# A change to a kernel

A Trainium2 kernel in raw Bass. Each change is traced through the code before it is run; then its result is given, and at the end why.

## The inputs

From the reference program:

~~~python
D_MODEL = 2048
BATCH = 1
SEQ = 256
DEPTH = 1
CHUNK = 64
N_MEM = 256
NORM_EPS = 1e-6
NEG_INF = -1e30
A_HEADS = 8
A_HEAD_DIM = 128
A_WIDTH = A_HEADS * A_HEAD_DIM
A_LEFT_CHUNKS = 8
A_BAND = (A_LEFT_CHUNKS + 1) * CHUNK
REL_CLIP = 128
B_HEADS = 16
B_HEAD_DIM = 64
B_WIDTH = B_HEADS * B_HEAD_DIM
DECAY_LORA = 64
ICLR_LORA = 64
GN_EPS = 64e-5
C_HEADS = 4
C_HEAD_DIM = 256
C_WIDTH = C_HEADS * C_HEAD_DIM
IN_SPLITS = (A_WIDTH,) * 4 + (B_WIDTH,) * 4 + (DECAY_LORA, ICLR_LORA) + (C_WIDTH,) * 2 + (D_MODEL,) * 3
IN_COLS = sum(IN_SPLITS)
BRANCH_WIDTH = D_MODEL // 2
N_BRANCH = 3
ATTN_HEAD_DIM = 128
ATTN_HEADS = BRANCH_WIDTH // ATTN_HEAD_DIM
ATTN_WIDTH = ATTN_HEADS * ATTN_HEAD_DIM
MOBA_BLOCK = 256
MOBA_TOPK = 3
QUERY_CHUNK = 64
GLA_HEADS = 4
GLA_VAL_DIM = BRANCH_WIDTH // GLA_HEADS
GLA_KEY_DIM = GLA_VAL_DIM // 2
GLA_KEY_WIDTH = GLA_HEADS * GLA_KEY_DIM
GLA_VAL_WIDTH = GLA_HEADS * GLA_VAL_DIM
GLA_GATE_RANK = 16
GLA_GATE_TAU = 16.0
GLA_CHUNK = 64
def setup_inputs(seed=0):
    out = dict(first_inputs(seed))
    for name, value in second_inputs(seed + 1).items():
        if name != "x":
            out[name + "_2"] = value
    return out
def setup_inputs(seed=0):
    import zlib
    import numpy as np
    out = dict(_drawn_inputs(seed))
    spreads = {}
    factors = {'a_q_g': 8.0,
     'a_k_g': 7.344,
     'b_mu_w': 29.662,
     'b_k_k': 62.408,
     'b_ln_b': 6.51,
     'mem_norm_g': 8.0,
     'c_q_g': 8.0,
     'c_k_g': 8.0,
     'gla_b_2': 8.0,
     'gla_norm_w_2': 23.996,
     'norm2_w_2': 4.585,
     'final_norm_w_2': 8.481,
     'a_rel_bias': 3.554,
     'b_k_a': 3.817}
    for name, (base, spread) in spreads.items():
        noise = np.random.default_rng([zlib.crc32(name.encode()), seed]).standard_normal(out[name].shape)
        drawn = base * np.exp(spread * noise) if base else spread * noise
        out[name] = jnp.asarray(drawn.astype(out[name].dtype))
    for name, factor in factors.items():
        out[name] = (out[name] * factor).astype(out[name].dtype)
    return out
~~~

## The kernel

This version passes the check below. Parts that the changes do not touch are left out, as marked.

~~~python
from collections import Counter, namedtuple
from contextlib import ExitStack
import numpy as np
import concourse.bass as bass
from concourse import mybir
ALU = mybir.AluOpType
ACT = mybir.ActivationFunctionType
F32 = mybir.dt.float32
F32R = mybir.dt.float32r
U8 = mybir.dt.uint8
AX = mybir.AxisListType.X
P = 128
T = 256
D = 2048
KD = D // P
# ... lines 16 to 21 left out
UNIT = 1024
RING = 4
LEAD = 3
# ... lines 25 to 33 left out
KINDS = {"wide": (2, 4), "rows": (2, 4), "pair": (2, 4), "trio": (2, 3), "narrow": (4, 1)}
DMAS = {"wide": 1, "rows": 1, "pair": 2, "trio": 2, "narrow": 1}
def plan_stream():
    blocks, phases = [], {}
# ... lines 38 to 77 left out
    units, first = [], []
    for m, b in enumerate(blocks):
        first.append(len(units))
        units.extend((m, u) for u in range(b.kt // KINDS[b.kind][0]))
# ... lines 82 to 90 left out
CROSS = {"norm_g": 0, "merged": 4, "norm1_w_2": 8, "merged_2": 12, "norm2_w_2": 16, "ffn": 20}
def build(nc, dram, out):
    blocks, phases, units, first = plan_stream()
    n_units = len(units)
    landed = []
# ... lines 96 to 99 left out
    with ExitStack() as ctx:
        sem_of = {}
        def sem(name):
            if name not in sem_of:
                sem_of[name] = ctx.enter_context(nc.semaphore(name))
            return sem_of[name]
        def sb(name, shape, dt=F32, where=ctx):
            return where.enter_context(nc.sbuf_tensor(name, shape, dt))
        w_raw = sb("w_raw", [P, RING, UNIT])
        w_hi = sb("w_hi", [P, RING, UNIT], F32R)
        w_lo = sb("w_lo", [P, RING, UNIT], F32R)
        xr = sb("xr", [P, 2, D])
        gain = sb("gain", [P, D])
        stat = sb("stat", [P, 16])
        h_hi = sb("h_hi", [P, KD, T], F32R)
        h_lo = sb("h_lo", [P, KD, T], F32R)
# ... lines 116 to 128 left out
        small = sb("small", [P, 32])
# ... lines 130 to 139 left out
        f_t = sb("f_t", [P, 2, UNIT])
        rel = nc.dram_tensor("rel_scratch", (8, 384), F32, kind="Internal")
        def unit_size(n):
            k, tiles = KINDS[blocks[units[n][0]].kind]
            return k * tiles * P
        def area(kb, *shape):
            at, size = int(kb * 256), int(np.prod(shape))
            assert at + size <= ARENA, (kb, shape)
            v = arena[:, at:at + size]
            if len(shape) == 2:
                v = v.rearrange("p (a b) -> p a b", b=shape[1])
            return v
# ... lines 152 to 163 left out
        ps = ctx.enter_context(nc.psum_tensor("ps", [P, 4, 512], F32))
        psA, psB, psC, psD = (ps[:, b, :] for b in range(4))
        psCD = ps[:, 2:4, :].rearrange("p a b -> p (a b)")
# ... lines 167 to 172 stand in the diff
        r_d, r_rkv = area(46.75, 3, T), area(49.75, 3, T)
        r_sg, r_aa, r_kk, r_sq, r_rs = (area(52.75 + j, T) for j in range(5))
        r_cs, r_e1, r_e2 = (area(57.75 + 1.125 * j, 2, CHUNK + 1) for j in range(3))
        r_at, r_bt, r_kt, r_rt, r_rk = (area(61.25 + j, T) for j in range(5))
        r_cm, r_x, r_xt, r_g, r_ak, r_arb, r_ark, r_vbk = (area(66.25 + 2 * j, 4, P) for j in range(8))
        r_s = area(82.25, 64)
        r_w, r_u = r_sg, r_sq
        r_o, r_dd, r_t, r_o2, r_af = r_kk, r_rs, r_d[:, 0, :], r_d[:, 1, :], r_d[:, 2, :]
        mg, sig, prod = area(32, 2, D), area(48, UNIT), area(52, UNIT)
        att_v = area(56, 2, BW)
        att_s, att_pt, att_t = [area(48, 2, T), area(50, 2, T)], area(52, 2, T), area(54, 2 * T)
        a_bias, a_hankel = [area(64, 2, T), area(66, 2, T)], [area(68, T), area(69, T)]
        ext = area(70, 384)[0:8, :]
        hn_sq, hn_rs = area(64, UNIT), area(68, UNIT)
        c_q, c_z = area(72, KB, T), area(16, KB, T)
        sig_c, sig_3 = area(0, 4 * UNIT), area(56, 4 * UNIT)
        mem_rows = [area(56, D), area(64, D)]
        mem_t = [area(24, UNIT), area(28, UNIT)]
        c_k, c_vraw, c_v = area(24, KB, T), area(56, KB, T), area(64, 2, BW)
        c_sq, c_rs = area(48, UNIT), area(52, UNIT)
        c_bias = area(80, 2, T)
        q_all = area(0, 3 * 2 * UNIT)
        q_q, q_k, q_vraw = area(0, KB, T), area(8, KB, T), area(16, KB, T)
        q_bias, q_dist = [area(32, 2, T), area(34, 2, T)], area(36, 2, T)
        l_q, l_k, l_vraw, l_z = area(24, 4, T), area(28, 4, T), area(64, KB, T), area(72, KB, T)
        l_down, l_up, l_v = area(80, T), area(81, 512), area(56, 2, BW)
# ... lines 199 to 215 left out
        class Seen:
            def __init__(self, eng):
                self.eng, self.n = eng, Counter()
            def need(self, name, k=1):
                self.n[name] += k
                self.eng.wait_ge(sem(name), self.n[name])
            def skip(self, name, k=1):
                self.n[name] += k
        def wait_evacuated(eng, m):
            eng.wait_ge(sem(f"evacuated{m % 2}"), m // 2 + 1)
        def units_of(name):
            m0, body = phases[name]
            return range(first[m0], last_unit(m0 + body - 1) + 1)
        def run(unit, name):
            for n in units_of(name):
                unit(n)
        def filler(unit, names):
            todo = [n for name in names for n in units_of(name)]
            def fill(k=1):
                for _ in range(k):
                    if todo:
                        unit(todo.pop(0))
            fill.drain = lambda: fill(len(todo))
            return fill
        def piece(v, j):
            return v[:, :, 512 * j:512 * j + 512]
        def halves(v):
            return v.rearrange("p (a b) -> p a b", a=2)
        def tiles4(v, j):
            return v[:, 4 * j:4 * j + 4, :].rearrange("p a b -> p (a b)")
        def source(b, u):
            per = KINDS[b.kind][0]
            w = dram[b.weight].rearrange("l (k p) n -> (l k) p n", p=P).rearrange("k p n -> p k n")
            w = w[:, per * u:per * u + per, :]
            if b.kind == "narrow":
                return w[:, :, b.col:b.col + 128]
            if b.kind in ("wide", "rows"):
                return w[:, :, b.col:b.col + 512]
            q, base = KINDS[b.kind][1], {"pair": B_COL, "trio": V_COL}[b.kind]
            return w[:, :, base:base + 1024 * q].rearrange("p k (q c) -> p k q c", q=q)[:, :, :, b.col - base:b.col - base + P]
        @block.sync
        def _(sp):
            x_in = dram["x"].rearrange("b (a p) d -> p (b a) d", p=P)
            for j in range(4):
                sp.dma_start(piece(xr, j), piece(x_in, j)).then_inc(sem(f"x_landed{j}"), 16)
            def load_gain(name):
# ... lines 262 to 267 stand in the diff
                sp.dma_start(rows1[v1[name]:v1[name] + rows, :], src).then_inc(sem("rows_landed"), 16)
            n_dma = len(ROWS1)
            for name, rows in ROWS2:
                at = v2[name]
                if name == "b_mu_w":
                    sp.dma_start(rows2[at:at + 1, 0:64], dram["b_mu_w"]).then_inc(sem("rows_landed"), 16)
                    sp.dma_start(rows2[at:at + 1, 64:128], dram["b_mu_a"]).then_inc(sem("rows_landed"), 16)
# ... lines 275 to 277 left out
                if name == "b_r_k":
                    src = src.rearrange("l h d -> l (h d)")
                src = src.rearrange("l k (r c) -> (l k r) c", c=P) if len(src.shape) == 3 else src.rearrange("l (r c) -> (l r) c", c=P)
# ... lines 281 to 300 stand in the diff
                if name == "lora":
                    continue
                if name in ("o", "o2", "ffn_down"):
                    sp.wait_ge(sem("norm_rows"), 4 * ("o", "o2", "ffn_down").index(name) + 4)
                    load_gain({"o": "norm1_w_2", "o2": "norm2_w_2", "ffn_down": "final_norm_w_2"}[name])
# ... lines 306 to 314 stand in the diff
            def link(ins):
                ins.then_inc(sem("pool_step"), 1)
                seen.need("pool_step")
            pool.memset(ident[:], 0.0)
            link(pool.memset(small[:], 0.0))
            link(pool.memset(small[:, 24:25], EPS))
            link(pool.memset(small[:, 25:26], GN_EPS))
            pool.affine_select(out=ident[:], in_=ident[:], compare_op=ALU.not_equal, fill=1.0, base=0,
                               pattern=[[-1, P]], channel_multiplier=1).then_inc(sem("ident_ready"), 1)
# ... lines 324 to 330 left out
            pool.memset(lora[:, 0:1], 0.0)
            pool.memset(r_cs[:, :, 0:1], 0.0).then_inc(sem("zeros_ready"), 1)
            def mask(dst, *selects):
                work = m_work[:, 0:dst.shape[1]]
# ... lines 335 to 413 left out
        def _(act):
            seen = Seen(act)
            def root(dst, src, eps=EPS):
                at = {EPS: 24, GN_EPS: 25, 0.0: 26}[eps]
                act.activation(dst, src, ACT.Sqrt, bias=small[:, at:at + 1]).then_inc(sem("root_ready"), 1)
            def hi(n):
                slot = n % RING
                if n >= RING:
                    act.wait_ge(sem("unit_used"), n - RING + 1)
                act.wait_ge(sem(f"landed{slot}"), landed[n])
                size = unit_size(n)
                act.activation(w_hi[:, slot, 0:size], w_raw[:, slot, 0:size], ACT.Copy).then_inc(sem("hi_done"), 1)
            def evacuate(m):
                b, g = blocks[m], gp[:, m % 2, :]
                done = sem(f"evacuated{m % 2}")
# ... lines 429 to 432 left out
                tiles = g.rearrange("p (a b) -> p a b", b=T)
                if kind == "lora":
                    act.activation(lora[:, 1:T + 1], g[:, 0:T], ACT.Copy).then_inc(done, 1)
                elif kind == "rwkv":
# ... lines 437 to 440 left out
                    act.activation(raw[:, 3, 1:T + 1], tiles[:, 3, :], ACT.Silu).then_inc(done, 1)
                elif kind == "a_cols":
                    dst = (a_q, a_k, a_vraw, a_z)[a // 2][:, 4 * (a % 2):4 * (a % 2) + 4, :]
                    act.activation(dst, tiles, ACT.Silu if a >= 6 else ACT.Copy).then_inc(done, 1)
                elif kind == "c_cols":
                    dst = (c_q, c_z)[a // 2][:, 4 * (a % 2):4 * (a % 2) + 4, :]
                    act.activation(dst, tiles, ACT.Silu if a >= 2 else ACT.Copy).then_inc(done, 1)
                elif kind == "l_cols":
                    dst = (l_q[:, :, :], l_k[:, :, :], l_vraw[:, 0:4, :], l_vraw[:, 4:8, :], l_z[:, 0:4, :], l_z[:, 4:8, :])[a]
                    act.activation(dst, tiles, ACT.Silu if a >= 4 else ACT.Copy).then_inc(done, 1)
                elif kind == "mem":
                    dst = (c_k, c_vraw)[a // 2][:, 4 * (a % 2):4 * (a % 2) + 4, :]
                    act.activation(dst, tiles, ACT.Copy).then_inc(done, 1)
                elif kind == "gla_down":
                    act.activation(l_down, g[:, 0:T], ACT.Copy).then_inc(done, 1)
                elif kind == "conv":
                    if a >= 2:
                        act.wait_ge(sem("conv_done"), a - 1)
                    act.activation(v_raw[a % 2][:, :, :], tiles[:, 0:3, :], ACT.Copy).then_inc(done, 1)
                elif kind == "gate":
                    wait_evacuated(act, m - 1)
                    act.activation(sig, g, ACT.Sigmoid).then_inc(done, 1)
                elif kind in ("gate_c", "gate_3"):
                    dst = sig_c if kind == "gate_c" else sig_3
                    act.activation(dst[:, a * UNIT:(a + 1) * UNIT], g, ACT.Sigmoid).then_inc(done, 1)
# ... lines 466 to 473 stand in the diff
                m, _ = units[n]
                if n == last_unit(m):
                    evacuate(m)
            def cross_high(dst):
                seen.need("cross_turned")
                act.activation(dst, cross[(seen.n["cross_turned"] - 1) % 2], ACT.Copy).then_inc(sem("cross_hi"), 1)
            def row_sums(j, sq, ready):
                ready(j)
                act_n["sums"] += 1
                if act_n["sums"] > 1:
                    act.wait_ge(sem("row_sums"), act_n["sums"] - 1)
                for a in range(2):
                    ins = act.activation(sq[:, a, :], xr[:, a, 512 * j:512 * j + 512], ACT.Square, scale=D ** -0.5,
                                         accum_out=stat[:, 4 * a + j:4 * a + j + 1])
                ins.then_inc(sem("row_sums"), 1)
            def row_root():
                seen.need("row_mean")
                root(stat[:, 8:10], stat[:, 8:10])
            def block_units(m):
                return range(first[m], last_unit(m) + 1)
            def norm_high(fill, k):
                cross_high(tiles4(h_hi, 0))
                cross_high(tiles4(h_hi, 1))
                fill(k)
# ... lines 498 to 513 stand in the diff
                    ready(half)
                    if act_n["hn"]:
                        act.wait_ge(sem("hn_sq_used"), act_n["hn"])
                    act_n["hn"] += 1
                    act.activation(buf, src[:, 4 * half:4 * half + 4, :].rearrange("p a b -> p (a b)"), ACT.Square,
                                   scale=size ** -0.5).then_inc(sem("hn_sq"), 1)
# ... lines 520 to 525 left out
            def attention(which, n_heads, dt, fill, fills):
                h0 = HEAD0[which]
                for h in range(n_heads + 1):
                    if h < n_heads:
# ... lines 530 to 532 left out
                        for tt in range(2):
                            k = 2 * (g % 2) + tt
                            ins = act.activation(s[:, tt, :], s[:, tt, :], ACT.Exp, bias=small[:, k:k + 1],
                                                 accum_out=small[:, 4 + k:5 + k])
# ... lines 537 to 540 left out
            def split_y(g0, dt):
                seen.need("y_t")
                act.activation(y_hi[:, g0 * dt:g0 * dt + dt, :].rearrange("p a b -> p (a b)"), att_t[:, 0:dt * T],
                               ACT.Copy).then_inc(sem("y_hi"), 1)
            def pair(p, fill):
# ... lines 546 to 555 left out
                for c in range(2):
                    act.activation(r_e1[:, c, :], r_cs[:, c, :], ACT.Exp, bias=small[:, 16 + c:17 + c], scale=-KAPPA)
                    ins = act.activation(r_e2[:, c, :], r_cs[:, c, :], ACT.Exp, bias=small[:, 18 + c:19 + c], scale=KAPPA)
                ins.then_inc(sem("decays"), 1)
                fill(3)
                for l in range(1, LEVELS):
                    act.wait_ge(sem("g_done"), p * (LEVELS - 1) + l)
                    act.activation(one_of_pair(r_g, l, 1), packed(psB, l), ACT.Copy).then_inc(sem("g_read"), 1)
# ... lines 564 to 566 left out
                act.activation(r_o, psB[:, 0:T], ACT.Copy).then_inc(sem("o_read"), 1)
                fill()
                act.wait_ge(sem("dev_ready"), p + 1)
                act.activation(r_sq, r_dd, ACT.Square, scale=1.0 / 8).then_inc(sem("dev_sq"), 1)
                act.wait_ge(sem("var_done"), p + 1)
                root(r_aa, psC[:, T:2 * T], GN_EPS)
# ... lines 573 to 584 stand in the diff
            act.wait_ge(sem("lora_shifted"), 1)
            act.activation(lora_x[0:64, :], lora_x[0:64, :], ACT.Tanh).then_inc(sem("lora_ready"), 1)
            fill.drain()
            for p in range(KB):
                fill = filler(unit, [f"B{p + 1}", f"A{p}"] if p + 1 < KB else [f"A{p}", "gate_b0"])
                pair(p, fill)
                fill.drain()
            fill = filler(unit, ["gate_b"])
# ... lines 593 to 595 left out
            fill = filler(unit, ["C"])
            attention("a", 8, 1, fill, 4)
            fill.drain()
            fill = filler(unit, ["gate_a"])
            fill(8)
            for a in range(2):
                act.wait_ge(sem(f"mem_landed{a}"), 16)
                for q in range(2):
                    if a:
                        act.wait_ge(sem("mem_sums"), q + 1)
                    act.activation(mem_t[q], mem_rows[a][:, q * UNIT:(q + 1) * UNIT], ACT.Square, scale=D ** -0.5,
                                   accum_out=small[:, 20 + 2 * a + q:21 + 2 * a + q]).then_inc(sem("mem_sums"), 1)
# ... lines 608 to 611 left out
            act.wait_ge(sem("unit_used"), first[phases["mem"][0]])
            for q in range(4):
                act.wait_ge(sem("turn_copied"), TURNS["a"] + 2 * q + 2)
                act.activation(tiles4((y_hi, y_lo)[q // 2], q % 2), mem_t[q % 2], ACT.Copy).then_inc(sem("mem_hi"), 1)
# ... lines 616 to 637 left out
            act.activation(l_exp, l_exp, ACT.Exp, scale=-1.0).then_inc(sem("act_step"), 1)
# ... lines 639 to 641 left out
            def decays(h):
                cs = l_cs[:, h * T:(h + 1) * T]
                act.activation(l_e1, cs, ACT.Exp, scale=1.0 / 16)
                act.activation(l_e2, cs, ACT.Exp, scale=-1.0 / 16).then_inc(sem("gla_decays"), 1)
            act.wait_ge(sem("gla_cs"), 1)
            decays(0)
            for h in range(4):
                fill(5)
                act.wait_ge(sem("gla_o"), h + 1)
                act.activation(l_sq[:, :, :].rearrange("p a b -> p (a b)"), psC, ACT.Square, scale=1.0 / 16).then_inc(sem("gla_sq"), 1)
# ... lines 652 to 655 left out
                seen.need("gla_y")
                act.activation(y_hi[:, 2 * h:2 * h + 2, :].rearrange("p a b -> p (a b)"), l_y, ACT.Copy).then_inc(sem("y_hi"), 1)
# ... lines 658 to 661 left out
            run(unit, "gate_2")
            act.wait_ge(sem("unit_used"), last_unit(phases["gate_3"][0] - 1) + 1)
            for q in range(2):
                act.wait_ge(sem("conv_done"), 4 * q + 4)
# ... lines 666 to 687 stand in the diff
            def link(ins):
                ins.then_inc(sem("dve_step"), 1)
                seen.need("dve_step")
            def inverse_root(dst, least=None):
                seen.need("root_ready")
                if least is not None:
                    link(dve.tensor_scalar(dst, dst, least, None, ALU.max))
                link(dve.reciprocal(dst, dst))
            def lo(n):
                slot = n % RING
                dve.wait_ge(sem("hi_done"), n + 1)
                size = unit_size(n)
                dve.tensor_tensor(w_lo[:, slot, 0:size], w_raw[:, slot, 0:size], w_hi[:, slot, 0:size].bitcast(F32), ALU.subtract)\
                    .then_inc(sem("lo_done"), 1)
            def evacuate(m):
                b, g = blocks[m], gp[:, m % 2, :]
                done = sem(f"evacuated{m % 2}")
# ... lines 705 to 707 left out
                if kind == "merge0":
                    wait_evacuated(dve, m - 1)
                    dve.tensor_tensor(piece(mg, a), halves(sig), halves(g), ALU.mult).then_inc(done, 1)
                elif kind in ("merge", "merge_c", "merge_3"):
# ... lines 712 to 716 left out
                    dve.tensor_tensor(prod, gate, g, ALU.mult).then_inc(done, 1)
                    wait_evacuated(dve, m)
                    dve.tensor_tensor(piece(mg, a), piece(mg, a), halves(prod), ALU.add).then_inc(sem("added"), 1)
                elif kind == "residual":
# ... lines 721 to 727 stand in the diff
                        dve.wait_ge(sem("gla_zeros"), 1)
                    raw = v_raw[a % 2]
                    link(dve.tensor_tensor(v_cu[:, 2:T + 2], raw[:, 1, :], raw[:, 2, :], ALU.mult))
# ... lines 731 to 734 left out
            def unit(n):
                if n + LEAD < n_units:
                    lo(n + LEAD)
                m, _ = units[n]
                if n == last_unit(m):
                    if blocks[m].evac in ("merge", "merge_c", "merge_3"):
                        dve.wait_ge(sem("lo_done"), n + LEAD + 1)
                    evacuate(m)
            def block_units(m):
                return range(first[m], last_unit(m) + 1)
            def cross_low(dst, rounded):
                seen.need("cross_hi")
                dve.tensor_tensor(dst, cross[(seen.n["cross_hi"] - 1) % 2], rounded.bitcast(F32), ALU.subtract).then_inc(sem("cross_lo"), 1)
            dve_n = Counter()
            def turn(dsts):
                for dst in dsts:
                    seen.need("turned")
                    dve.tensor_copy(dst, ps[:, (seen.n["turned"] - 1) % 2, :]).then_inc(sem("turn_copied"), 1)
# ... lines 753 to 759 stand in the diff
                                                       gain[:, 512 * j:512 * j + 512], ALU.mult, ALU.mult)
                    ins.then_inc(sem("norm_rows"), 1)
                def low(j):
                    cross_low(tiles4(h_lo, j), tiles4(h_hi, j))
                row_scales()
# ... lines 765 to 770 stand in the diff
                fill(1)
                scaled(2)
                fill(k - 1)
                scaled(3)
# ... lines 775 to 787 stand in the diff
                    for hd in range(4 // per_head):
                        r = rs[:, hd * T:(hd + 1) * T]
                        link(dve.reciprocal(r, r))
                        for t in range(hd * per_head, (hd + 1) * per_head):
                            v = dst[:, 4 * half + t, :]
                            ins = dve.scalar_tensor_tensor(v, v, g2(gain, t % per_head), r, ALU.mult, ALU.mult)
# ... lines 794 to 797 left out
            def attention(which, n_heads, dt, biases, z, fill, fills):
                h0 = HEAD0[which]
                scale = (dt * P) ** -0.5
                def scores(h):
# ... lines 802 to 808 left out
                    dve.scalar_tensor_tensor(s[:, :, :].rearrange("p a b -> p (a b)"), ps[:, 2 + g % 2, :], scale,
# ... lines 810 to 813 left out
                    dve.tensor_scalar(small[:, k:k + 2], small[:, 8 + k:10 + k], -1.0, None, ALU.mult).then_inc(sem("max_ready"), 1)
# ... lines 815 to 843 left out
            def pair(p, fill):
# ... lines 845 to 864 left out
                dve.tensor_scalar(small[:, 18:20], mid, -KAPPA, None, ALU.mult).then_inc(sem("mid_ready"), 1)
# ... lines 866 to 925 left out
                link(dve.tensor_scalar(r_dd, r_dd, g2("b_ln_w", p), g2("b_ln_b", p), ALU.mult, ALU.add))
                link(dve.tensor_tensor(r_dd, r_dd, r_kk, ALU.add))
# ... lines 928 to 937 stand in the diff
            link(dve.tensor_copy(vec2[:, 0:n_rows2], psA[:, P:P + n_rows2]))
            dve.tensor_scalar(one_minus_ka[:], vec2[:, v2["b_k_a"]:v2["b_k_a"] + 8], -1.0, 1.0, ALU.mult, ALU.add)\
# ... lines 940 to 943 left out
            link(dve.tensor_tensor(lora_x, lora[:, 0:T], lora[:, 1:T + 1], ALU.subtract))
            dve.scalar_tensor_tensor(lora_x, lora_x, g2("b_mu_w"), lora[:, 1:T + 1], ALU.mult, ALU.add).then_inc(sem("lora_shifted"), 1)
            fill.drain()
            for p in range(KB):
                fill = filler(unit, [f"B{p + 1}", f"A{p}"] if p + 1 < KB else [f"A{p}", "gate_b0"])
# ... lines 949 to 951 left out
            fill = filler(unit, ["gate_b"])
# ... lines 953 to 956 left out
            fill = filler(unit, ["C"])
# ... lines 958 to 960 left out
            fill = filler(unit, ["gate_a"])
# ... lines 962 to 964 left out
            dve.tensor_tensor(small[:, 28:30], sums[:, :, 0], sums[:, :, 1], ALU.add).then_inc(sem("mem_mean"), 1)
            inverse_root(small[:, 28:30])
            for a in range(2):
                dve.tensor_scalar(mem_rows[a], mem_rows[a], small[:, 28 + a:29 + a], None, ALU.mult).then_inc(sem("mem_scaled"), 1)
# ... lines 969 to 975 left out
            for q in range(4):
                if q >= 2:
                    dve.wait_ge(sem("mem_lo"), q - 1)
                for g in range(2):
                    seen.need("turned")
                    src = ps[:, (seen.n["turned"] - 1) % 2, :]
                    for t in range(2):
                        dst = mem_t[q % 2][:, g * 512 + t * T:g * 512 + (t + 1) * T]
# ... lines 984 to 1047 left out
                fill(3)
            fill.drain()
            run(unit, "gate_2")
# ... lines 1051 to 1059 stand in the diff
                for a in range(2):
                    part = xr[:, a, 512 * j:512 * j + 512]
                    ins = dve.tensor_tensor(part, part, gain[:, 512 * j:512 * j + 512], ALU.mult)
# ... lines 1063 to 1070 stand in the diff
                if m == m1 + 1:
                    seen.need("gain_landed", 16)
                if m > m1:
# ... lines 1074 to 1086 stand in the diff
            tiles_of = lambda v, n: [v[:, k, :] for k in range(n)]
            operands = {"h": (tiles_of(h_hi, KD), tiles_of(h_lo, KD)), "y": (tiles_of(y_hi, KB), tiles_of(y_lo, KB)),
                        "f": (tiles_of(f_hi, KF), tiles_of(f_lo, KF)),
                        "mem": (tiles_of(y_hi, KB) + tiles_of(y_lo, KB), tiles_of(mem_lo, KD))}
            def unit(n, part=None):
                m, u = units[n]
                b, slot, s = blocks[m], n % RING, m % 2
                k_tiles, tiles = KINDS[b.kind]
                x_hi, x_lo = operands[b.operand]
                if part != 1:
                    if u == 0 and m >= 2:
                        wait_evacuated(pe, m - 2)
                    pe.wait_ge(sem("lo_done"), n + 1)
                    if m in operand_ready:
                        name, before, size = operand_ready[m]
                        pe.wait_ge(sem(name), before + (u * k_tiles + k_tiles - 1) // size + 1)
                last_k = b.kt - 1
                half = k_tiles // 2
                for j in {None: range(k_tiles), 0: range(half), 1: range(half, k_tiles)}[part]:
                    k = u * k_tiles + j
                    if b.kind == "rows":
                        wh, wl = (w[:, slot, j * 512:(j + 1) * 512] for w in (w_hi, w_lo))
                        for a in range(2):
                            o = gp[:, s, a * 512:(a + 1) * 512]
                            xh, xl = (x[k][:, a * P:(a + 1) * P] for x in (x_hi, x_lo))
                            pe.matmul(o, xh, wh, start=(k == 0), stop=False)
                            pe.matmul(o, xl, wh, start=False, stop=False)
                            ins = pe.matmul(o, xh, wl, start=False, stop=(k == last_k))
                        continue
                    for c in range(tiles):
                        o = gp[:, s, c * T:(c + 1) * T]
                        at = (j * tiles + c) * P
                        wh, wl = w_hi[:, slot, at:at + P], w_lo[:, slot, at:at + P]
                        pe.matmul(o, wh, x_hi[k], start=(k == 0 and c % 2 == 0), stop=False, skip_group_check=True)
                        pe.matmul(o, wh, x_lo[k], start=False, stop=False, skip_group_check=True)
                        ins = pe.matmul(o, wl, x_hi[k], start=False, stop=(k == last_k), skip_group_check=True)
                if part != 0:
                    ins.then_inc(sem("unit_used"), 1)
            def fill_halves(names):
                todo = [(n, part) for name in names for n in units_of(name) for part in range(2)]
                def fill(k=1):
                    for _ in range(int(2 * k)):
                        if todo:
                            n, part = todo.pop(0)
# ... lines 1131 to 1133 left out
            operand_ready = {
# ... lines 1135 to 1139 left out
                phases["o"][0]: ("cross_lo", CROSS["merged"], 4),
                phases["Q"][0]: ("cross_lo", CROSS["norm1_w_2"], 4),
                phases["up_3"][0]: ("y_lo", KB + 24, 4),
                phases["o2"][0]: ("cross_lo", CROSS["merged_2"], 4),
                phases["ffn"][0]: ("cross_lo", CROSS["norm2_w_2"], 4),
                phases["ffn_down"][0]: ("cross_lo", CROSS["ffn"], 4)}
            def block_units(m):
                return range(first[m], last_unit(m) + 1)
            def turn_rows(e, src):
                if e >= 2:
                    pe.wait_ge(sem("cross_lo"), e - 1)
                for c in range(4):
                    for a in range(2):
                        ins = pe.transpose(cross[e % 2][:, c * T + a * P:c * T + (a + 1) * P], src[:, a, c * P:(c + 1) * P], ident[:])
                ins.then_inc(sem("cross_turned"), 1)
            def norm(name, fill, k):
                e = CROSS[name]
                def turn_scaled(j):
                    pe.wait_ge(sem("norm_rows"), 4 * ("norm_g", "norm1_w_2", "norm2_w_2").index(name) + j + 1)
                    turn_rows(e + j, n_x[j % 2])
                turn_scaled(0)
                turn_scaled(1)
                fill(k)
# ... lines 1163 to 1169 stand in the diff
                        unit(n)
                        if n == first[m] + TURN_AT and m0 < m <= m1:
# ... lines 1172 to 1177 stand in the diff
                        pe.wait_ge(sem("turn_copied"), pe_n["turn"] - 1)
                    bank = ps[:, pe_n["turn"] % 2, :]
                    for j, src in enumerate(tiles):
# ... lines 1181 to 1184 left out
            def heads_norm(per_head, buf, fill, fills):
                for _ in range(2):
                    seen.need("hn_sq")
# ... lines 1188 to 1231 left out
            def pair(p, fill):
# ... lines 1233 to 1245 left out
                cols = slice(p * P, (p + 1) * P)
                if p:
                    pe.wait_ge(sem("y_lo"), p)
                pe.matmul(psA[:, 0:T], w2a2[0:64, cols], lora_x[0:64, :], start=True, stop=True).then_inc(sem("rows_done"), 1)
                fill(0.5)
                seen.need("rows_done")
                pe.matmul(psA[:, T:2 * T], w2a2[64:128, cols], lora_x[64:128, :], start=True, stop=True).then_inc(sem("lora_z"), 1)
# ... lines 1253 to 1342 left out
            pe.wait_ge(sem("ident_ready"), 1)
# ... lines 1344 to 1404 left out
            for h in range(4):
# ... lines 1406 to 1416 left out
                for c in range(3):
                    half = slice(64 * (c % 2), 64 * (c % 2) + 64)
# ... lines 1419 to 1439 left out
                fill(5)
            fill.drain()
# ... lines 1442 to 1455 stand in the diff
                        turn_rows(CROSS["ffn"] + i, halves(f_t[:, 1, :]))
def kernel(**inputs):
# ... lines 1458 to 1465 left out
    out = nc.dram_tensor("out_x", (1, T, D), F32, kind="ExternalOutput").ap()
# ... lines 1467 to 1469 left out
~~~

## The check

Each version is built for the chip and then run in the instruction-level simulator with its race detector on. The run must end, and the outputs must be finite and agree with the reference within bounds. A version can fail by a data race, a semaphore race, a deadlock, NaN or inf, wrong values, a read of memory that it has not written, or a refusal by the build. The simulator fills memory that was never written with NaN and refuses most reads of bytes that still belong to an earlier tile. The race detector takes semaphore waits and drains, with what follows from them, as order. Queue order serves between TensorE's matmuls and transposes, except in the row-tile case below; on another engine it does not order a compute instruction's write after an earlier compute instruction's read, whatever the distance. It also counts as data races, when nothing orders them, two engines on one PSUM bank and 32-partition quadrant, reads included; two matmuls from different row tiles of one tiling mode into one bank and quadrant; and two Pool instructions in which different Q7 cores both read or both write the same 16 partitions, the cores being counted from each operand's start partition. A wait on an engine's compute instruction covers its earlier compute instructions. Most reads of SBUF or PSUM bytes last written under another tensor's name are refused, padding included.

## Change 1, to the kernel above

~~~diff
--- before.py
+++ after.py
@@ -167,6 +167,7 @@
         cross = [ps[:, 2 * e:2 * e + 2, :].rearrange("p a b -> p (a b)") for e in range(2)]
         rows1, rows2 = area(16, P), area(16.5, P)
         n_x, n_junk = [area(64, 2, 512), area(68, 2, 512)], area(72, 2, 512)
+        g_x = [area(56 + 4 * j, 2, 512) for j in range(4)]
         a_q, a_k, a_vraw, a_z = area(0, KB, T), area(8, KB, T), area(16, KB, T), area(24, KB, T)
         r_raw = [area(32, 4, T + 1), area(36.25, 4, T + 1)]
         lora, lora_x, w2a2 = area(40.5, T + 1), area(41.75, T), area(42.75, BW)
@@ -262,6 +263,20 @@
                 src = dram[name]
                 sp.dma_start(gain[:], bass.AP(src.tensor, src.offset, [[0, P], [1, D]])).then_inc(sem("gain_landed"), 16)
             load_gain("norm_g")
+            def unit(n):
+                m, u = units[n]
+                b, slot = blocks[m], n % RING
+                if n >= RING:
+                    sp.wait_ge(sem("lo_done"), n - RING + 1)
+                k, tiles = KINDS[b.kind]
+                dst = w_raw[:, slot, 0:k * tiles * P].rearrange("p (k n) -> p k n", k=k)
+                if DMAS[b.kind] == 1:
+                    sp.dma_start(dst, source(b, u)).then_inc(sem(f"landed{slot}"), 16)
+                    return
+                for j in range(k):
+                    sp.dma_start(dst[:, j, :].rearrange("p (q c) -> p q c", q=tiles), source(b, u)[:, j])\
+                        .then_inc(sem(f"landed{slot}"), 16)
+            run(unit, "lora")
             for name, rows in ROWS1:
                 src = dram[name]
                 src = src.rearrange("l (r c) -> (l r) c", c=P) if len(src.shape) == 2 else src.rearrange("(r c) -> r c", c=P)
@@ -281,20 +296,6 @@
                 sp.dma_start(rows2[at:at + rows, :], src).then_inc(sem("rows_landed"), 16)
                 n_dma += 1
             assert n_dma == N_ROW_DMAS
-            def unit(n):
-                m, u = units[n]
-                b, slot = blocks[m], n % RING
-                if n >= RING:
-                    sp.wait_ge(sem("lo_done"), n - RING + 1)
-                k, tiles = KINDS[b.kind]
-                dst = w_raw[:, slot, 0:k * tiles * P].rearrange("p (k n) -> p k n", k=k)
-                if DMAS[b.kind] == 1:
-                    sp.dma_start(dst, source(b, u)).then_inc(sem(f"landed{slot}"), 16)
-                    return
-                for j in range(k):
-                    sp.dma_start(dst[:, j, :].rearrange("p (q c) -> p q c", q=tiles), source(b, u)[:, j])\
-                        .then_inc(sem(f"landed{slot}"), 16)
-            run(unit, "lora")
             sp.dma_start(w2a2[0:64, :], dram["b_w2"].rearrange("l k n -> (l k) n")).then_inc(sem("w2_landed"), 16)
             sp.dma_start(w2a2[64:128, :], dram["b_a2"].rearrange("l k n -> (l k) n")).then_inc(sem("w2_landed"), 16)
             for name in phases:
@@ -306,9 +307,10 @@
                 run(unit, name)
             out_rows = out.rearrange("b (a p) d -> (b a) p d", p=P)
             for a in range(2):
-                sp.wait_ge(sem(f"out_ready{a}"), 1)
-                sp.dma_start(out_rows[a], xr[:, a, :]).then_inc(sem("out_stored"), 16)
-            sp.wait_ge(sem("out_stored"), 32)
+                for part, cols in (("head", slice(0, 1536)), ("tail", slice(1536, D))):
+                    sp.wait_ge(sem(f"out_{part}{a}"), 1)
+                    sp.dma_start(out_rows[a][:, cols], xr[:, a, cols]).then_inc(sem("out_stored"), 16)
+            sp.wait_ge(sem("out_stored"), 64)
         @block.gpsimd
         def _(pool):
             seen = Seen(pool)
@@ -466,8 +468,12 @@
                 elif kind == "q_cols":
                     act.activation(q_all[:, a * UNIT:(a + 1) * UNIT], g, ACT.Copy).then_inc(done, 1)
                 elif kind == "ffn_gate":
+                    act.wait_ge(sem("scale_ready"), 1)
                     wait_evacuated(act, m - 1)
-                    act.activation(f_t[:, 0, :], g, ACT.Silu).then_inc(done, 1)
+                    for t in range(2):
+                        ins = act.activation(f_t[:, 0, t * 512:(t + 1) * 512], g[:, t * 512:(t + 1) * 512], ACT.Silu,
+                                             scale=stat[:, 8 + t:9 + t])
+                    ins.then_inc(done, 1)
             def unit(n):
                 if n + LEAD < n_units:
                     hi(n + LEAD)
@@ -498,16 +504,19 @@
                 cross_high(tiles4(h_hi, 2))
                 fill(k)
                 cross_high(tiles4(h_hi, 3))
-            def up_and_project(up, project, sq):
+            def up_and_project(up, project, sq, next_high=False):
                 m0, m1 = phases[up][0], phases[project][0]
                 for m in range(m0, m1 + 4):
                     for n in block_units(m):
                         unit(n)
                         if n == first[m] + TURN_AT and m0 < m <= m1:
                             cross_high(tiles4(h_hi, m - m0 - 1))
+                        if next_high and m == m1 + 3 and n - first[m] in (2, 4, 6):
+                            cross_high(tiles4(h_hi, (n - first[m]) // 2 - 1))
                     if m >= m1:
                         row_sums(m - m1, sq, lambda j: wait_evacuated(act, m1 + j))
-                row_root()
+                if not next_high:
+                    row_root()
             act_n = Counter()
             def heads_norm(src, size, buf, rs, fill, fills, ready=lambda half: None):
                 for half in range(2):
@@ -573,12 +582,14 @@
                 fill()
                 act.wait_ge(sem("rwkv_t"), p + 1)
                 act.activation(y_hi[:, p, :], r_t, ACT.Copy).then_inc(sem("y_hi"), 1)
-            for n in range(LEAD):
-                hi(n)
+            act.wait_ge(sem("ident_ready"), 1)
+            act.activation(small[:, 27:28], small[:, 26:27], ACT.Sqrt)
             for j in range(4):
                 row_sums(j, n_junk, lambda j: act.wait_ge(sem(f"x_landed{j}"), 16))
-            act.wait_ge(sem("ident_ready"), 1)
+            hi(0)
             row_root()
+            hi(1)
+            hi(2)
             fill = filler(unit, ["lora", "B0"])
             norm_high(fill, 1)
             fill(5)
@@ -666,22 +677,23 @@
                 act.activation(y_hi[:, 4 * q:4 * q + 4, :].rearrange("p a b -> p (a b)"),
                                v_y[:, 4 * q:4 * q + 4, :].rearrange("p a b -> p (a b)"), ACT.Copy).then_inc(sem("y_hi"), 1)
             run(unit, "gate_3")
-            up_and_project("up_3", "o2", n_junk)
-            fill = filler(unit, ["ffn"])
-            norm_high(fill, 2)
+            up_and_project("up_3", "o2", n_junk, True)
             m0, m1 = phases["ffn"][0], phases["ffn_down"][0]
             for m in range(m0, m1 + 4):
                 for n in block_units(m):
-                    if n >= first[m0] + 4:
-                        unit(n)
+                    unit(n)
+                    if n == first[m0]:
+                        row_root()
+                    if n == first[m0] + 1:
+                        cross_high(tiles4(h_hi, 3))
                     if n == first[m] + TURN_AT and m0 < m <= m1 and (m - m0) % 2 == 0:
                         cross_high(tiles4(f_hi, (m - m0) // 2 - 1))
                 if m >= m1:
                     row_sums(m - m1, halves(f_t[:, 0, :]), lambda j: wait_evacuated(act, m1 + j))
             row_root()
-            act.wait_ge(sem("rows_scaled"), 4)
+            act.wait_ge(sem("rows_scaled"), 3)
             act.wait_ge(sem("root_final"), 1)
-            act.activation(xr[:, 1, :], xr[:, 1, :], ACT.Copy, scale=stat[:, 9:10]).then_inc(sem("out_ready1"), 1)
+            act.activation(xr[:, 1, 0:1536], xr[:, 1, 0:1536], ACT.Copy, scale=stat[:, 9:10]).then_inc(sem("out_head1"), 1)
         @block.vector
         def _(dve):
             seen = Seen(dve)
@@ -721,7 +733,11 @@
                     dve.tensor_tensor(piece(xr, a), piece(xr, a), halves(g), ALU.add).then_inc(done, 1)
                 elif kind == "ffn_up":
                     wait_evacuated(dve, m - 1)
-                    dve.tensor_tensor(f_t[:, 1, :], f_t[:, 0, :], g, ALU.mult).then_inc(done, 1)
+                    for t in range(2):
+                        part = slice(t * 512, (t + 1) * 512)
+                        ins = dve.scalar_tensor_tensor(f_t[:, 1, part], g[:, part], stat[:, 8 + t:9 + t], f_t[:, 0, part],
+                                                       ALU.mult, ALU.mult)
+                    ins.then_inc(done, 1)
                 elif kind == "conv":
                     wait_evacuated(dve, m)
                     if a == 0:
@@ -753,7 +769,7 @@
             def row_scales():
                 seen.need("row_sums", 4)
                 dve.tensor_reduce(stat[:, 8:10], stat[:, 0:8].rearrange("p (a b) -> p a b", b=4), AX, ALU.add).then_inc(sem("row_mean"), 1)
-            def norm(fill, k):
+            def norm(fill, k, lead=0):
                 def scaled(j):
                     for a in range(2):
                         ins = dve.scalar_tensor_tensor(n_x[j % 2][:, a, :], xr[:, a, 512 * j:512 * j + 512], stat[:, 8 + a:9 + a],
@@ -765,6 +781,8 @@
                 inverse_root(stat[:, 8:10])
                 seen.need("gain_landed", 16)
                 scaled(0)
+                for n in range(lead):
+                    lo(n)
                 scaled(1)
                 low(0)
                 low(1)
@@ -775,13 +793,23 @@
                 low(2)
                 fill(k)
                 low(3)
-            def up_and_project(up, project):
+            def up_and_project(up, project, next_rows=False):
                 m0, m1 = phases[up][0], phases[project][0]
                 for m in range(m0, m1 + 4):
                     for n in block_units(m):
                         unit(n)
                         if n == first[m] + TURN_AT and m0 < m <= m1:
                             cross_low(tiles4(h_lo, m - m0 - 1), tiles4(h_hi, m - m0 - 1))
+                        if next_rows and m == m1 + 3 and n - first[m] in (2, 4, 6):
+                            j = (n - first[m]) // 2 - 1
+                            cross_low(tiles4(h_lo, j), tiles4(h_hi, j))
+                    if next_rows and m >= m1:
+                        j = m - m1
+                        if j == 0:
+                            seen.need("gain_landed", 16)
+                        wait_evacuated(dve, m)
+                        cols = gain[:, 512 * j:512 * j + 512].unsqueeze(1).to_broadcast([P, 2, 512])
+                        dve.tensor_tensor(g_x[j], piece(xr, j), cols, ALU.mult).then_inc(sem("norm_rows"), 1)
             def heads_norm(dst, gain, per_head, rs, fill, fills):
                 for half in range(2):
                     seen.need("root_ready")
@@ -928,10 +956,8 @@
                 dve.tensor_tensor(r_t, r_dd, raw[:, 3, 1:T + 1], ALU.mult).then_inc(sem("rwkv_t"), 1)
                 fill()
                 low_y(y_hi[:, p, :], y_lo[:, p, :], r_t)
-            for n in range(LEAD):
-                lo(n)
             fill = filler(unit, ["lora", "B0"])
-            norm(fill, 1)
+            norm(fill, 1, LEAD)
             fill(2)
             dve.wait_ge(sem("vec_turned"), 1)
             dve.tensor_copy(vec1[:, 0:n_rows1], psA[:, 0:n_rows1])
@@ -1051,9 +1077,7 @@
             for q in range(2):
                 low_y(y_hi[:, 4 * q:4 * q + 4, :], y_lo[:, 4 * q:4 * q + 4, :], v_y[:, 4 * q:4 * q + 4, :].rearrange("p a b -> p (a b)"))
             run(unit, "gate_3")
-            up_and_project("up_3", "o2")
-            fill = filler(unit, ["ffn"])
-            norm(fill, 2)
+            up_and_project("up_3", "o2", True)
             m0, m1 = phases["ffn"][0], phases["ffn_down"][0]
             def scale_piece(j):
                 seen.need("row_sums")
@@ -1063,8 +1087,14 @@
                 ins.then_inc(sem("rows_scaled"), 1)
             for m in range(m0, m1 + 4):
                 for n in block_units(m):
-                    if n >= first[m0] + 4:
-                        unit(n)
+                    unit(n)
+                    if n == first[m0]:
+                        row_scales()
+                    if n == first[m0] + 1:
+                        seen.need("root_ready")
+                        dve.reciprocal(stat[:, 8:10], stat[:, 8:10]).then_inc(sem("scale_ready"), 1)
+                        cross_low(tiles4(h_lo, 3), tiles4(h_hi, 3))
+                        dve.wait_ge(sem("scale_ready"), 1)
                     if n == first[m] + TURN_AT and m0 < m <= m1 and (m - m0) % 2 == 0:
                         i = (m - m0) // 2 - 1
                         cross_low(tiles4(f_lo, i), tiles4(f_hi, i))
@@ -1074,13 +1104,14 @@
                     scale_piece(m - m1 - 1)
             seen.need("row_sums")
             dve.tensor_reduce(stat[:, 8:10], stat[:, 0:8].rearrange("p (a b) -> p a b", b=4), AX, ALU.add).then_inc(sem("row_mean"), 1)
-            seen.skip("row_sums", -1)
-            scale_piece(3)
             seen.need("root_ready")
             dve.reciprocal(stat[:, 8:10], stat[:, 8:10]).then_inc(sem("root_final"), 1)
             seen.need("root_final")
-            dve.wait_ge(sem("rows_scaled"), 4)
-            dve.tensor_scalar(xr[:, 0, :], xr[:, 0, :], stat[:, 8:9], None, ALU.mult).then_inc(sem("out_ready0"), 1)
+            dve.wait_ge(sem("rows_scaled"), 3)
+            dve.tensor_scalar(xr[:, 0, 0:1536], xr[:, 0, 0:1536], stat[:, 8:9], None, ALU.mult).then_inc(sem("out_head0"), 1)
+            for a in range(2):
+                dve.scalar_tensor_tensor(xr[:, a, 1536:D], xr[:, a, 1536:D], stat[:, 8 + a:9 + a], gain[:, 1536:D],
+                                         ALU.mult, ALU.mult).then_inc(sem(f"out_tail{a}"), 1)
         @block.tensor
         def _(pe):
             seen = Seen(pe)
@@ -1163,7 +1194,7 @@
                 turn_scaled(2)
                 fill(k)
                 turn_scaled(3)
-            def up_and_project(up, project, e, added):
+            def up_and_project(up, project, e, added, next_rows=False):
                 m0, m1 = phases[up][0], phases[project][0]
                 for m in range(m0, m1 + 4):
                     for n in block_units(m):
@@ -1172,6 +1203,11 @@
                             j = m - m0 - 1
                             pe.wait_ge(sem("added"), added + j + 1)
                             turn_rows(e + j, piece(mg, j))
+                        if next_rows and m == m1 + 3 and n - first[m] in (2, 4, 6):
+                            turn_next((n - first[m]) // 2 - 1)
+            def turn_next(j):
+                pe.wait_ge(sem("norm_rows"), 8 + j + 1)
+                turn_rows(CROSS["norm2_w_2"] + j, g_x[j])
             def turn(batches):
                 for tiles in batches:
                     if pe_n["turn"] >= 2:
@@ -1442,14 +1478,13 @@
             pe.wait_ge(sem("y_lo"), KB + 24)
             run(unit, "gate_2")
             run(unit, "gate_3")
-            up_and_project("up_3", "o2", CROSS["merged_2"], 12)
-            fill = filler(unit, ["ffn"])
-            norm("norm2_w_2", fill, 2)
+            up_and_project("up_3", "o2", CROSS["merged_2"], 12, True)
             m0, m1 = phases["ffn"][0], phases["ffn_down"][0]
             for m in range(m0, m1 + 4):
                 for n in block_units(m):
-                    if n >= first[m0] + 4:
-                        unit(n)
+                    unit(n)
+                    if n == first[m0] + 1:
+                        turn_next(3)
                     if n == first[m] + TURN_AT and m0 < m <= m1 and (m - m0) % 2 == 0:
                         i = (m - m0) // 2 - 1
                         wait_evacuated(pe, m - 1)
~~~

### Trace

1. Hunks in order.
- `g_x`: four [P,2,512] arena views at 56, 60, 64, 68.
- SP: `unit` and `run(unit, "lora")` move ahead of the row loads. Stores split into head and tail, with `out_stored` at 64.
- ACT: `ffn_gate` takes a scale from `stat[:, 8:10]` after `scale_ready`. `up_and_project` gains `next_high`. A Sqrt writes `small[:, 27:28]`, `hi(0..2)` move, and the ffn loop takes every unit plus `row_root` and `cross_high(3)`. The final head covers 1536 columns.
- DVE: `ffn_up` scales, `norm` gains `lead`, `up_and_project` writes `g_x`. The ffn loop gains `row_scales`, a reciprocal and `cross_low(3)`. The tail is fused with gain.
- PE: `turn_next` turns `g_x` at e = 16..19, three times in the last o2 block and once in ffn.

2. SP start. Lora is "narrow", four k tiles a unit, kt 16, so four units n=0..3. `if n >= RING` is false for all, so nothing waits. Their semaphores are `landed{slot}`, cumulative, and the order of units is unchanged. The row loads move later, and nothing before `vec_turned` needs them.

3. Start on ACT and DVE. Can moving `hi`/`lo` lock? ACT runs Sqrt, row_sums 1..4, `hi(0)`, `row_root`, `hi(1)`, `hi(2)`. `row_root` needs `row_mean`, which DVE gives after `row_sums` 4 with no `lo` before it. DVE then takes `root_ready`, gain, `scaled(0)`, then `lo(0..2)` on `hi_done` 1..3. ACT reaches `hi(2)` with no need of `lo`. The first fill on ACT and DVE handles n=0 with `hi(3)`/`lo(3)`, so the sequence 0,1,2,3 holds and no circle forms.

4. The new Sqrt reads `small[:, 26:27]`. The Pool memsets are each linked by a wait on `pool_step`, and the `ident_ready` increment follows them, so the ACT wait orders both the read and the write of column 27. The printed users of `small` are 0..11, 16..26 and 28..29. Others are in lines left out. It has no explicit bias, as `act.activation(l_exp, l_exp, ACT.Exp, scale=-1.0)` also has none.

5. `g_x` bytes. Each holds 1024 floats, 4 of the 256-float units: 56..60 up to 68..72. `sig_3` occupies 56..72. Does `g_x[0]` overwrite a gate still being read? `merge_3` reads the gate into `prod` with an increment, then `wait_evacuated(dve, m)`, so all four reads have been waited for on DVE before o2 begins. The ACT writes of `sig_3` precede those reads through the same chain. `n_junk` at 72..76 and `mg` at 32..48 are disjoint. PE's `l_v` reads at 56..64 precede gate_3's write of the same bytes, which lies before everything here.

6. `g_x[j]` operands: `piece(xr, j)` is [P,2,512], gain broadcast to the same, output the same, all SBUF. `wait_evacuated(dve, m)` makes the residual's write complete. Gain: SP waits `norm_rows` 8 (norm_g 4 + norm1 4), then loads norm2; DVE needs `gain_landed` at j=0. The final gain load waits for 12, reached with `g_x[3]`, so no read of the old gain is pending.

7. Overwriting `h_hi` while o2 still reads it is the sharpest suspicion. The o2 block is "rows", two k tiles a unit, eight units.
- At u=2 of block m1+3 PE issues `turn_next(0)`; its `cross_turned` 17 follows units 0..2, which read k=0..5. ACT then overwrites k=0..3. PE matmuls complete in program order (Trainium skill, TensorE), so those reads are done.
- At u=4, k=4..7 (units 2,3).
- At u=6, k=8..11 (units 4,5).
- At ffn unit 1, k=12..15, after o2's units 6,7.

`h_lo` is written by `cross_low` after `cross_hi`, which follows the same turn. The earlier DVE read of `h_hi` tile 0 (cross_lo 13) is covered, since e=16 waits cross_lo 15.

8. Cross banks. e=16 uses `cross[0]`; the previous user e=14 is released by cross_lo 15. e=17 waits 16, e=18 waits 17, e=19 waits 18. `turn_next` waits norm_rows 9, 10, 11, 12; the first three are written after blocks m1..m1+2, before DVE enters m1+3. ffn starts at `CROSS["ffn"]` = 20, so numbering continues.

9. Deadlock through o2's last block. PE at u=4 needs cross_lo 17-1=16. DVE gives it at its u=2, after `lo` of u=5, needing ACT `hi` of u=5, whose `unit_used` asks only that u=1 finished. ACT's `cross_high` at its u=2 needs only PE u=2 and the turn. The middle case u=6 shifts by two. No cycle.

10. ffn entry, with f = first[m0].
- DVE: `lo(f+3)`, then `row_scales` on 4 further `row_sums`, the last coming after ACT waits block m1+3's evacuation, which DVE has already done.
- ACT: `hi(f+3)`, then `row_root` on `row_mean`.
- At f+1 DVE needs `hi(f+4)`; ACT asks unit_used f+1, meaning PE unit f, which needs cross_lo 17. PE then runs unit f+1 (also 17), turns e=19, ACT `cross_high(3)`, DVE `cross_low(3)` makes 20. ffn unit 6 asks 16 + 13//4 + 1 = 20, later than the turn.
- `scale_ready` rises at DVE f+1, while ACT asks for it only at block m0's last unit.

11. Deferred scaling. "rows" output has tokens on partitions, halves t=0,1 in columns t*512, so `stat[:, 8+t:9+t]` is the right scalar. ACT computes silu(r·g), DVE (g·r)·f_t[0]: equal to normalising first. `scalar_tensor_tensor` has one PSUM tensor, one SBUF tensor and one pointer scalar, within the one-PSUM-input rule. The increment sits on the second half; a wait covers the first.

12. `stat[:, 8:10]` reuse. The final reduce overwrites what ACT ffn_gate and DVE ffn_up read. It follows `row_sums` waits on later ACT work, and ACT's work follows DVE's ffn_up through `evacuated`, PE and cross waits. Likewise DVE's `xr` read for `g_x` precedes the ffn_down residual write: norm_rows 12 to PE, cross_turned, cross_hi, DVE's wait.

13. End. `scale_piece` runs for j=0,1,2, so `rows_scaled` reaches 3, matching both waits. Removing `skip(-1)` with `scale_piece(3)` leaves one `row_sums` need for j=3, which balances. The tail columns are multiplied by stat and gain together, after `root_final` and after ACT's read of piece 3. ACT's head 0:1536 and DVE's tail are disjoint. Four stores give 64.

14. Weighing. No fault stood up. The riskiest access is the early overwrite of `h_hi` inside o2's last block, closed by `seen.need("cross_turned")` after a PE turn behind the units that read those tiles. Unseen uses of `small` column 27 and the layouts of `f_hi`/`f_lo` leave slight doubt. The forecast is that the version passes.

Verdict before the run: it passes the check (chance of passing: 86 in 100).

### Result

The version passed the check. It also gave the right result on a Trainium2 chip.

## Why change 1 passed

A near version deadlocked:

~~~text
DeadlockException: Deadlock detected!
simulate(): machine quiescent with 11 timeline(s) still parked — deadlock:
  Core 0: ACT waits for DVE, DVE waits for ACT.
  Core 0: ACT is stuck at I-5463 (Activation, kernel.py:420): row_mean (Sem145) is 2 and must be >= 3. DVE I-9485 (TensorReduce, kernel.py:768) would add 1, but comes 1 instruction after I-9483, where DVE is stuck; 1 more instruction would add to it.
  Core 0: DVE is stuck at I-9483 (TensorTensor, kernel.py:709): hi_done (Sem144) is 715 and must be >= 716. ACT I-5466 (Activation, kernel.py:427) would add 1, but comes 2 instructions after I-5463, where ACT is stuck; 260 more instructions would add to it.
[cut]
~~~

From that version to this one:

~~~diff
--- before.py
+++ after.py
@@ -516,5 +516,6 @@
                     if m >= m1:
                         row_sums(m - m1, sq, lambda j: wait_evacuated(act, m1 + j))
-                row_root()
+                if not next_high:
+                    row_root()
             act_n = Counter()
             def heads_norm(src, size, buf, rs, fill, fills, ready=lambda half: None):
@@ -682,4 +683,6 @@
                 for n in block_units(m):
                     unit(n)
+                    if n == first[m0]:
+                        row_root()
                     if n == first[m0] + 1:
                         cross_high(tiles4(h_hi, 3))
~~~

The easiest break is at the entry to the ffn loop, where the row mean and the weight splitting cross between ACT and DVE. On DVE, `unit(n)` at `n == first[m0]` issues `lo(n + LEAD)`, which waits for `hi_done`, and only then `row_scales()`, which raises `row_mean`. ACT must therefore issue `hi(n + LEAD)` before it waits for `row_mean`. The passing version does so: `if not next_high:` keeps `row_root()` out of the end of `up_and_project`, and the loop calls it after `unit(n)`.

The near version still called `row_root()` at the end of `up_and_project`, before that unit. Its message shows the circle: ACT I-5463 needs `row_mean` 3 and has 2; DVE I-9485 would add it but stands behind I-9483, which needs `hi_done` 716 and has 715; ACT I-5466 would add that but stands behind I-5463. Likely I-9483 is the `lo` for n = 715, three past the first ffn unit.

The rule comes from the code and the message: each engine issues its stream in order, so work that another engine needs before it can raise a semaphore must not stand behind a wait for that semaphore. Here `hi(first[m0] + 3)` asks only that its weights have landed and that the last o2 unit is done on PE, and neither of these needs the statistic.

The trace in hindsight. Step 10 decided it: DVE's `lo(f+3)` before `row_scales`, ACT's `hi(f+3)` before `row_root`, exactly the order the near version lacked.

Step 9 is false in "PE at u=4 needs cross_lo 17-1=16. DVE gives it at its u=2". Count 16 comes from the low part of e=15, issued in block m1; DVE's u=2 gives 17, which PE first needs at u=6 (e=18). The sentence "The middle case u=6 shifts by two" inherits the slip. The conclusion that no cycle exists stands.

Steps 2 and 11 took the kinds of the lora and ffn blocks from left-out lines. The pass settles, for the check and the one chip run, the doubts about column 27 of `small` and the `f_hi`/`f_lo` layouts.

To carry over. When a statistic's wait moves into a loop that also prefetches weights across two engines, compare both engines' issue order around that wait: the prefetch that the other engine needs before it can signal must come first.
